# A change to a kernel

A Trainium2 kernel in raw Bass. Each change is traced through the code before it is run; then its result is given, and at the end why.

## The inputs

From the reference program:

~~~python
D_MODEL = 1024
BATCH = 1
SEQ = 1024
DEPTH = 1
N_HEADS = 8
HEAD_DIM = 64
ATTN_WIDTH = N_HEADS * HEAD_DIM
IDX_HEADS = 8
IDX_DIM = 64
IDX_SCALE = (IDX_HEADS ** -0.5) * (IDX_DIM ** -0.5)
TOPK_MAX = 256
Q_BLOCK = 128
POOL_WINDOWS = (2, 4, 8, 16)
POOL_GROUPS = len(POOL_WINDOWS)
POOL_WIDTH = 512
POOL_GROUP_WIDTH = POOL_WIDTH // POOL_GROUPS
N_BRANCHES = 2
D_FF = -(-8 * D_MODEL // (3 * 256)) * 256
RMS_EPS = 1e-6
NEG_BIG = -1e30
IN_COLS = (ATTN_WIDTH, HEAD_DIM, HEAD_DIM, IDX_HEADS * IDX_DIM, IDX_DIM, IDX_HEADS,
           POOL_WIDTH, N_BRANCHES * D_MODEL)
D_IN = int(sum(IN_COLS))
IN_SPLITS = [int(c) for c in np.cumsum(IN_COLS)[:-1]]
kernel_name = "hybrid_dsa_pool_gated_block"
_drawn_inputs = setup_inputs
def setup_inputs(seed: int = 0) -> dict:
    key = jax.random.key(seed)
    ks = jax.random.split(key, 16)
    f32 = jnp.float32
    def w(k, shape, fan_in):
        return jax.random.normal(k, shape, f32) * (fan_in ** -0.5)
    def gain(k, shape):
        return 1.0 + 0.02 * jax.random.normal(k, shape, f32)
    L = DEPTH
    return {
        "x": jax.random.normal(ks[0], (BATCH, SEQ, D_MODEL), f32),
        "norm_mix": gain(ks[1], (L, D_MODEL)),
        "w_in": w(ks[2], (L, D_MODEL, D_IN), D_MODEL),
        "q_norm": gain(ks[3], (L, HEAD_DIM)),
        "k_norm": gain(ks[4], (L, HEAD_DIM)),
        "w_pool_group": w(ks[5], (L, POOL_GROUPS, POOL_GROUP_WIDTH, POOL_GROUP_WIDTH), POOL_GROUP_WIDTH),
        "pool_scale": gain(ks[6], (L, POOL_WIDTH)),
        "w_branch_attn": w(ks[7], (L, ATTN_WIDTH, D_MODEL), ATTN_WIDTH),
        "w_branch_pool": w(ks[8], (L, POOL_WIDTH, D_MODEL), POOL_WIDTH),
        "w_out": w(ks[9], (L, D_MODEL, D_MODEL), D_MODEL),
        "norm_ffn": gain(ks[10], (L, D_MODEL)),
        "w_ffn_gate": w(ks[11], (L, D_MODEL, D_FF), D_MODEL),
        "w_ffn_up": w(ks[12], (L, D_MODEL, D_FF), D_MODEL),
        "w_ffn_down": w(ks[13], (L, D_FF, D_MODEL), D_FF),
    }
def setup_inputs(seed=0):
    import zlib
    import numpy as np
    out = dict(_drawn_inputs(seed))
    spreads = {}
    factors = {'q_norm': 8.0, 'k_norm': 8.0, 'pool_scale': 5.833, 'norm_ffn': 4.348}
    for name, (base, spread) in spreads.items():
        noise = np.random.default_rng([zlib.crc32(name.encode()), seed]).standard_normal(out[name].shape)
        drawn = base * np.exp(spread * noise) if base else spread * noise
        out[name] = __import__('jax').numpy.asarray(drawn.astype(out[name].dtype))
    for name, factor in factors.items():
        out[name] = (out[name] * factor).astype(out[name].dtype)
    return out
~~~

## The kernel

This version passes the check below. Parts that the changes do not touch are left out, as marked.

~~~python
from contextlib import ExitStack
import concourse.bass as bass
from concourse import mybir
F32 = mybir.dt.float32
F32R = mybir.dt.float32r
F16 = mybir.dt.float16
I32 = mybir.dt.int32
U8 = mybir.dt.uint8
ALU = mybir.AluOpType
ACT = mybir.ActivationFunctionType
AX = mybir.AxisListType
P = 128
HALF = 512
SLOT = 1024
RMS_EPS = 1e-6
TOPK_MAX = 256
POOL_WINDOWS = (2, 4, 8, 16)
PAD = max(POOL_WINDOWS)
MASKED = -3.0e38
PENALTY = -1e30
class Block:
    def __init__(self, products, at, i=0, step=0):
        self.slot = at % 2
        self.n = at + step * i
        self.turn = at // 2 + (step // 2) * i
        self.first = at < 2 and step == 0
        self.freed = None if self.first else products[at - 1] + step * i
def hybrid_block(nc, x, norm_mix, w_in, q_norm, k_norm, w_pool_group, pool_scale, w_branch_attn,
                 w_branch_pool, w_out, norm_ffn, w_ffn_gate, w_ffn_up, w_ffn_down, out):
    _, S, D = x.shape
    HD = q_norm.shape[1]
    AW = w_branch_attn.shape[1]
    NH = AW // HD
    PW = w_branch_pool.shape[1]
    G = PW // P
    F = w_ffn_gate.shape[2]
    IH = (w_in.shape[2] - AW - 2 * HD - HD - PW - 2 * D) // (HD + 1)
    NT, KD, KA, KP, NF = S // P, D // P, AW // P, PW // P, F // P
    KEEP = min(TOPK_MAX, S // 4)
    T0 = KEEP // P
    NS = NT - T0
    IDX_SCALE = (IH ** -0.5) * (HD ** -0.5)
    SLOPES = [2.0 ** (-8.0 * (h + 1) / NH) for h in range(NH)]
    assert (S, D, HD, NH, IH, G) == (1024, 1024, 64, 8, 8, 4) and NF % 2 == 0
    C_Q, C_KV, C_QI = 0, AW, AW + 2 * HD
    C_KI = C_QI + IH * HD
    C_U = C_KI + HD + IH
    C_GA = C_U + PW
    C_GP = C_GA + D
# ... lines 50 to 56 left out
    plan = []
# ... lines 58 to 75 left out
    at = {(kind, k): n for n, (kind, k, _, _) in enumerate(plan)}
    N_UP = len(plan)
    N_DN = N_UP + 2 * NF
    DR = NF // 2
    N_ALL = N_DN + 2 * DR
    PRODUCTS = [0]
    for n in range(N_ALL):
        PRODUCTS.append(PRODUCTS[-1] + (plan[n][3] if n < N_UP else 1))
    N_QI = PRODUCTS[at["kv", 0]]
    QI_ORDER = [(0, 0), (1, 0), (0, 1), (1, 1), (2, 0), (2, 1), (3, 0), (3, 1)]
    FIRST_SUM = [sum(k + 2 for k in range(g)) + 1 for g in range(G)]
    PRODUCTS[1] = 3
    def product(kind, k, part=0):
        return PRODUCTS[at[kind, k]] + part + 1
    def pooled_in(g):
        return g % 2
    def block(n, i=0, step=0):
        return Block(PRODUCTS, n, i, step)
    ATT = [(t, h) for t in range(NT) for h in range(NH)]
    QH = range(T0, NT)
    IDX = [(t, h) for t in QH for h in range(IH)]
    slots = []
    tied = {}
    for n in range(at["kv", 0], at["ba", 0]):
        kind, k = plan[n][:2]
        for q in range(2 if kind == "bp" else 4):
            if kind in ("kv", "q") and q in (1, 3):
                tied.setdefault(len(slots) + 1, []).append(("turn", kind, k, q // 2))
            if kind == "u" and q == 3:
                e = len(slots)
                tied.setdefault(e + 1, []).append(("window", k))
                tied.setdefault(e + 5, []).insert(0, ("pooled", k))
                tied.setdefault(e + 6, []).append(("mix", k, 0))
                tied.setdefault(e + 7, []).append(("mix", k, 1))
                if k == G - 1:
                    start_att = e + 9
            slots.append((n, q, []))
    n_stream = len(slots)
    us_pe = us_dve = 0.0
    idx = att = turned = prepped = 0
    TOP_BIT = 30
    search = [("sign",)] + [("bit", b) for b in range(TOP_BIT, -1, -1)] + [("select", t) for t in QH]
    found = 0
    s = 0
    while s < n_stream or att < len(ATT) + 3 or turned < NT:
        if s >= n_stream:
            slots.append((None, 0, []))
        side = slots[s][2]
        us_pe += 2.6 if s < n_stream else 0.5
        side.extend(tied.get(s, []))
        while idx < len(IDX) and us_dve < us_pe + 1:
            t, h = IDX[idx]
            side.append(("idx", idx))
            us_pe += 4 * (t + 1) * P / 2400
            us_dve = max(us_dve, us_pe) + (t + 1) * P / 960 + 0.1
            idx += 1
        if s == start_att:
            side += [("knorm",), ("qnorm", 0)]
        if s == start_att + 1:
            side += [("kturn", 0), ("qscale", 0)]
        if s == start_att + 2:
            side += [("kturn", 1), ("qturn", 0)]
        if s > start_att + 2 and att < len(ATT) + 3:
            i = att
            t, h = ATT[i] if i < len(ATT) else (NT, i - len(ATT))
            ready = t < T0 or t == NT or found >= TOP_BIT + 3 + t - T0
            if ready and (us_dve < us_pe + 3 or s >= n_stream):
                if h == 0 and t < T0:
                    side.append(("dist", t))
                    us_dve += 0.2
                if h == 2 and t:
                    side.append(("attend", t - 1))
                    us_dve += 0.8
                if i < len(ATT) + 2:
                    side.append(("att", i))
                    us_pe += 5 * (t + 1) * P / 2400
                    us_dve = max(us_dve, us_pe - 1) + 1.55 * (t + 1) * P / 960 + 0.4
                if t + 1 < NT:
                    side += {2: [("qnorm", t + 1)], 4: [("qscale", t + 1)], 5: [("qturn", t + 1)]}.get(h, [])
                    us_dve += {2: 0.6, 4: 0.6, 5: 1.3}.get(h, 0)
                att += 1
        if s > n_stream and turned < NT and att > NH * (turned + 1) + 2:
            side.append(("aturn", turned))
            us_dve += 0.6
            us_pe += 0.4
            turned += 1
        if idx == len(IDX):
            while found < len(search) and us_dve < us_pe + 1:
                side.append(search[found])
                if search[found][0] == "select":
                    us_dve += 8 * (search[found][1] + 1) * P / 960 + 0.5
                else:
                    us_dve += sum(P * (t + 1) for t in QH) / 1920 + 1.0
                found += 1
        if s >= n_stream:
            us_pe = max(us_pe, us_dve - 1)
        s += 1
    with ExitStack() as ctx:
        def sem(name):
            return ctx.enter_context(nc.semaphore(name))
        BASE = (nc.sbuf_base + 63) // 64 * 64
        KB = 1024
        A_CONST = BASE
        A_G = A_CONST + 512 + 2 * KB
        A_STAGE = A_G + 4 * KB
        A_R2 = A_STAGE + 24 * KB
        A_R1 = A_R2 + 64 * KB
        A_SC = A_R1 + 40 * KB
        SC_AT = [0] * NT
# ... lines 185 to 189 left out
        A_WORK = A_R3 + 28 * KB
        A_D01 = A_WORK + 16 * KB
        A_GB = A_D01 + 4 * 3 * P
        A_RANK = A_GB + 8 * KB
        A_SMALL = A_RANK + 2 * KB
        small = [A_SMALL]
        def sb(name, shape, dt, offset):
            return nc.alloc_sbuf_tensor_at(name, shape, dt, offset=offset)
        def tiny(name, n, dt=F32):
            a = sb(name, [P, n], dt, small[0])
            small[0] += (4 * n + 31) // 32 * 32
            return a
# ... lines 202 to 207 left out
        h_hi = sb("h_hi", [P, KD, S], F32R, A_R2)
        h_lo = sb("h_lo", [P, KD, S], F32R, A_R2 + 32 * KB)
# ... lines 210 to 218 left out
        KW = HD + IH
# ... lines 220 to 225 left out
        PADDED = 4 * (PAD + S)
# ... lines 227 to 234 left out
        pt_hi = sb("pt_hi", [P, KP, S], F32R, A_R1)
        pt_lo = sb("pt_lo", [P, KP, S], F32R, A_R1 + 16 * KB)
        gate = sb("gate", [P, 2, HALF], F32, A_GB)
        bp = sb("bp", [P, 2, HALF], F32, A_GB + 4 * KB)
# ... lines 239 to 253 left out
        g_attn = sb("g_attn", [P, KD, S], F32, A_R2 + 32 * KB)
# ... lines 255 to 291 left out
        ps = ctx.enter_context(nc.psum_tensor("ps", [P, 8, HALF], F32))
        ga_dram = nc.dram_tensor("ga_scratch", [P, KD, S], F32, kind="Internal").ap()
        mp_dram = nc.dram_tensor("mp_scratch", [P, KD, S], F32, kind="Internal").ap()
        x2_dram = nc.dram_tensor("x2_scratch", [P, NT, D], F32, kind="Internal").ap()
        def pair(b):
            return ps[:, b:b + 2, :].rearrange("p b n -> p (b n)")
        raw_landed = [sem("raw_landed0"), sem("raw_landed1")]
        hi_done, lo_done, products = sem("hi_done"), sem("lo_done"), sem("products")
# ... lines 300 to 320 left out
        ga_stored = [sem("ga_stored0"), sem("ga_stored1")]
# ... lines 322 to 324 left out
        qs_done, qt_done, qh_done, ql_done = sem("qs_done"), sem("qt_done"), sem("qh_done"), sem("ql_done")
        pen_done, dist_done, bias_done = sem("pen_done"), sem("dist_done"), sem("bias_done")
        qk_done, lg_done, nm_done, ex_done = sem("qk_done"), sem("lg_done"), sem("nm_done"), sem("ex_done")
        tp_done, pt_done, pv_done = sem("tp_done"), sem("pt_done"), sem("pv_done")
        ri_done, an_done, at_done, ah_done, al_done = (sem("ri_done"), sem("an_done"), sem("at_done"),
                                                       sem("ah_done"), sem("al_done"))
        ga_loaded, mp_loaded, x_loaded, gain2_in = sem("ga_loaded"), sem("mp_loaded"), sem("x_loaded"), sem("gain2_in")
        mg_done, mf_done, mh_done, ml_done = sem("mg_done"), sem("mf_done"), sem("mh_done"), sem("ml_done")
        x2_done, x2_stored, x2_loaded = sem("x2_done"), sem("x2_stored"), sem("x2_loaded")
        sq2_done, ms2_done, rs2_done = sem("sq2_done"), sem("ms2_done"), sem("rs2_done")
        xn2_done, tr2_done, xh2_done, xl2_done = sem("xn2_done"), sem("tr2_done"), sem("xh2_done"), sem("xl2_done")
        silu_done, act_done = sem("silu_done"), sem("act_done")
        ach_done, acl_done, ac_used = sem("ach_done"), sem("acl_done"), sem("ac_used")
        y_done, y_stored = sem("y_done"), sem("y_stored")
        engines = ctx.enter_context(nc.Block())
        def score_tile(t):
            return scores[:, SC_AT[t]:SC_AT[t] + (t + 1) * P]
        def dist_tile(t):
            return score_tile(t) if t >= T0 else dist01[:, t * P:(2 * t + 1) * P]
        def wait_evac(eng, kind, k, half):
            eng.wait_ge(evac, product(kind, k, half) - N_QI)
        def load(sp, b, src):
            if not b.first:
                sp.wait_ge(hi_done, b.n - 1)
                sp.wait_ge(lo_done, b.n - 1)
            c, n = src.shape[1], src.shape[2]
            dst = raw[:, b.slot, 0:c * n].rearrange("p (c n) -> p c n", c=c)
            sp.dma_start(dst, src).then_inc(raw_landed[b.slot], 16)
        def load_gate_up(sp, i):
            for b in range(2):
                for k, w in enumerate((w_g, w_u)):
                    f = 2 * i + b
                    cols = slice(f * P, (f + 1) * P) if isinstance(f, int) else bass.ds(f * P, P)
                    load(sp, block(N_UP + 2 * b + k, i, 4), w[:, :, cols])
        def multiplied(eng, kind, k, part=0):
            eng.wait_ge(products, product(kind, k, part))
        def slot_free(eng, m, s):
            if s == 0:
                eng.wait_ge(ac_used, m)
            else:
                eng.wait_ge(products, PRODUCTS[N_DN] + m)
        @engines.sync
        def _(sp):
# ... lines 368 to 395 left out
        def _(pool):
            state = {"n": 0}
            def split_lo(b, width=SLOT):
                pool.wait_ge(hi_done, b.n + 1)
                pool.wait_ge(raw_landed[b.slot], 16 * (b.turn + 1))
                if not b.first:
                    pool.wait_ge(products, b.freed)
                pool.tensor_tensor(w_lo[:, b.slot, :width], raw[:, b.slot, :width],
                                   w_hi[:, b.slot, :width].bitcast(F32), ALU.subtract).then_inc(lo_done, 1)
            def lo_until(n):
                while state["n"] < n:
                    k = state["n"]
                    src = plan[k][2] if k < N_UP else None
                    split_lo(block(k), src.shape[1] * src.shape[2] if src is not None else SLOT)
                    state["n"] += 1
# ... lines 411 to 417 left out
            pool.affine_select(out=ident[:], in_=ident[:], compare_op=ALU.not_equal, fill=1.0, base=0,
                               pattern=[[-1, P]], channel_multiplier=1).then_inc(ident_ready, 1)
            def rstd(k, n, sums, means, out_, ready, m_done, r_done, count):
                pool.wait_ge(ready, k)
                pool.tensor_scalar(means, sums, 1.0 / count, RMS_EPS, ALU.mult, ALU.add).then_inc(m_done, 1)
                pool.wait_ge(m_done, k)
                pool.tensor_tensor(out_, means, minus_half[:, 0:n], ALU.pow).then_inc(r_done, 1)
            def future(tile, t, fill, signal):
                diag = tile[:, t * P:(t + 1) * P]
                pool.affine_select(out=diag, in_=diag, compare_op=ALU.is_ge, fill=fill, base=0,
                                   pattern=[[-1, P]], channel_multiplier=1).then_inc(signal, 1)
# ... lines 429 to 434 left out
                    lo_until(2)
            lo_until(at["kv", 0] + 2)
            sums = 0
            for n, q, side in slots:
                if n is not None and q == 0:
                    lo_until(n + 2)
                if n is not None and q == 1 and plan[n][0] == "bp":
                    j = plan[n][1]
                    for half in range(2):
                        wait_evac(pool, "bp", j, half)
                        pool.tensor_tensor(bp[:, half, :], bp[:, half, :], gate[:, half, :],
                                           ALU.mult).then_inc(mp_done, 1)
                for what, *arg in side:
# ... lines 448 to 451 left out
                    elif what == "window":
                        g = arg[0]
                        w = POOL_WINDOWS[g]
                        if g == 0:
                            pool.wait_ge(acc_done, len(IDX))
                            for buf in (u_pad, win[0], win[1]):
                                pool.memset(buf[:, 0:PAD], 0.0).then_inc(pads, 1)
# ... lines 459 to 517 left out
        def _(act):
            state = {"n": 0}
            def split_hi(b, width=SLOT):
                act.wait_ge(raw_landed[b.slot], 16 * (b.turn + 1))
                if not b.first:
                    act.wait_ge(products, b.freed)
                    act.wait_ge(lo_done, b.n - 1)
                act.activation(w_hi[:, b.slot, :width], raw[:, b.slot, :width], ACT.Copy).then_inc(hi_done, 1)
            def hi_until(n):
                while state["n"] < n:
                    k = state["n"]
                    src = plan[k][2] if k < N_UP else None
                    split_hi(block(k), src.shape[1] * src.shape[2] if src is not None else SLOT)
                    state["n"] += 1
# ... lines 532 to 538 left out
            def indexer_keys(half):
                act.wait_ge(ki_done, half + 1)
                cols = slice(half * HALF, (half + 1) * HALF)
                for o in range(2):
                    act.activation(ki_hi[o * HD:(o + 1) * HD, cols], ps[0:HD, 2 + half, :], ACT.Copy).then_inc(kih_done, 1)
                act.activation(wi_t[HD:KW, cols], ps[HD:KW, 2 + half, :], ACT.Copy, scale=IDX_SCALE).then_inc(wit_done, 1)
            def indexer_queries(u):
                act.wait_ge(products, u + 1)
                b, half = QI_ORDER[u]
                cols = slice(half * HALF, (half + 1) * HALF)
                act.activation(qi[0:HD, 2 * b, cols], ps[0:HD, u % 2, :], ACT.Copy).then_inc(qih_done, 1)
                act.activation(qi[HD:P, 2 * b + 1, cols], ps[HD:P, u % 2, :], ACT.Copy).then_inc(qih_done, 1)
# ... lines 551 to 581 left out
            def q_squares(t):
                if t == 0:
                    act.wait_ge(nat_done, 2 * (KA + 1))
                else:
                    act.wait_ge(qss_done, t)
                act.activation(q_sq[:], q_nat[:, t, :], ACT.Square).then_inc(qsq_done, 1)
            def q_hi(t):
                act.wait_ge(qt_done, t + 1)
                if t == 0:
                    act.wait_ge(gq_ready, 1)
                for o in range(2):
                    rows = slice(o * HD, (o + 1) * HD)
                    act.activation(q_st[rows, t % 2, o::2, :], ps[rows, 7, :].rearrange("p (c n) -> p c n", c=NH // 2),
                                   ACT.Copy, scale=gq[rows, :]).then_inc(qh_done, 1)
            def softmax_exp(i):
                t, h = ATT[i]
                W = (t + 1) * P
                act.wait_ge(nm_done, i + 1)
                if h == 0 and t >= 2:
                    act.wait_ge(ri_done, t - 1)
                k = (t % 2) * NH + h
                act.activation(probs[:, i % 2, :W], probs[:, i % 2, :W], ACT.Exp, bias=neg_max[:, i % 2:i % 2 + 1],
                               accum_out=row_sum[:, k:k + 1]).then_inc(ex_done, 1)
            def probs_out(i):
                t, h = ATT[i]
                W = (t + 1) * P
                act.wait_ge(tp_done, i + 1)
                if i >= 2:
                    act.wait_ge(pv_done, i - 1)
                act.activation(probs_t[:, i % 2, :W], pair(4)[:, :W], ACT.Copy).then_inc(pt_done, 1)
            def stream_out(kind, k, half):
                multiplied(act, kind, k, half)
                src = ps[:, half, :]
                cols = slice(half * HALF, (half + 1) * HALF)
                if kind in ("kv", "q"):
                    u = 2 * (k + 1) + half if kind == "q" else half
                    if u >= 2:
                        act.wait_ge(turned_up, u - 1)
                    act.activation(nat_t[:, half, :], src, ACT.Copy).then_inc(evac, 1)
                elif kind == "u":
                    if k == 0 and half == 0:
                        act.wait_ge(acc_done, len(IDX))
                        act.wait_ge(is_done, len(IDX))
                    if k >= 1:
                        act.wait_ge(win_done, FIRST_SUM[k - 1])
                    if k >= 2:
                        act.wait_ge(plf_done, k - 1)
                    act.activation(u_raw[:, k % 2, cols], src, ACT.Copy).then_inc(u_copied, 1)
                    act.activation(u_pad[:, PAD + half * HALF:PAD + (half + 1) * HALF], src, ACT.Copy,
                                   scale=1.0 / POOL_WINDOWS[k]).then_inc(evac, 1)
                elif kind == "gp":
                    if k:
                        act.wait_ge(mp_done, 2 * (k - 1) + half + 1)
                    else:
                        act.wait_ge(ga_stored[half], 16)
                    act.activation(gate[:, half, :], src, ACT.Sigmoid).then_inc(evac, 1)
                elif kind == "bp":
                    if k:
                        act.wait_ge(mp_stored[half], 16 * k)
                    act.activation(bp[:, half, :], src, ACT.Copy).then_inc(evac, 1)
                elif kind == "ga":
                    if k >= 1:
                        act.wait_ge(mp_done, 2 * KD - 1 + half)
                        act.wait_ge(ga_stored[half], 16 * k)
                    act.activation(gate[:, half, :], src, ACT.Sigmoid).then_inc(evac, 1)
                    wait_evac(act, "ga", k, half)
                    act.dma_start(ga_dram[:, k, cols], gate[:, half, :]).then_inc(ga_stored[half], 16)
            for n, q, side in slots:
                if n is not None:
                    kind, k = plan[n][:2]
                    if kind == "ga" and q == 0 and k == 1:
                        for half in range(2):
                            act.wait_ge(mp_done, 2 * (KD - 1) + half + 1)
                            act.dma_start(mp_dram[:, KD - 1, half * HALF:(half + 1) * HALF],
                                          bp[:, half, :]).then_inc(mp_stored[half], 16)
                    if kind == "gp" and q == 0 and k:
                        for half in range(2):
                            act.wait_ge(mp_done, 2 * (k - 1) + half + 1)
                            act.dma_start(mp_dram[:, k - 1, half * HALF:(half + 1) * HALF],
                                          bp[:, half, :]).then_inc(mp_stored[half], 16)
                    if q == 0:
                        hi_until(n + 2)
                    if kind == "bp":
                        stream_out(kind, k, q)
                    elif q % 2:
                        stream_out(kind, k, q // 2)
                    if n == at["ba", 0] - 1 and q == 3:
                        for half in range(2):
                            act.wait_ge(mp_stored[half], 16 * KD)
                            act.wait_ge(ga_stored[half], 16 * KD)
                        act.dma_start(g_attn[:], ga_dram).then_inc(ga_loaded, 16)
                        act.dma_start(m_pool[:], mp_dram).then_inc(mp_loaded, 16)
                for what, *arg in side:
                    if what == "turn":
                        kind, k, half = arg
                        u = 2 * (k + 1) + half if kind == "q" else half
                        act.wait_ge(turned_up, u + 1)
# ... lines 679 to 681 left out
                    elif what == "idx":
                        i = arg[0]
                        t, h = IDX[i]
                        W = (t + 1) * P
# ... lines 686 to 730 left out
            act.wait_ge(at_done, NT)
            act.dma_start(gain[:], norm_ffn.broadcast_to([P, D])).then_inc(gain2_in, 16)
            hi_until(at["ba", 0] + 2)
            for j in range(KD):
# ... lines 735 to 738 left out
            act.wait_ge(mf_done, KD)
            act.dma_start(x2[:], x[0].rearrange("(t p) d -> p t d", p=P)).then_inc(x_loaded, 16)
            hi_until(N_UP)
            for t in range(NT + 1):
# ... lines 743 to 757 left out
            def gate_up(i):
                for b in range(2):
                    split_hi(block(N_UP + 2 + 2 * b, i, 4))
                    act.wait_ge(products, PRODUCTS[N_UP] + 4 * i + 2 * b + 1)
                    if not isinstance(i, int):
                        act.wait_ge(act_done, 2 * i + b - 1)
                    act.activation(silu[:, b, :], pair(4 * b), ACT.Silu).then_inc(silu_done, 1)
                    split_hi(block(N_UP + 3 + 2 * b, i, 4))
# ... lines 766 to 769 left out
            def act_hi_split(m, f, s, first=False):
                if not first:
                    slot_free(act, m, s)
                    act.wait_ge(acl_done, 2 * m + s - 1)
                src = act_t[:, f, :] if isinstance(f, int) else act_t[:, bass.ds(f, 1), :].rearrange("p o n -> p (o n)")
                act.activation(ac_hi[:, s, :], src, ACT.Copy).then_inc(ach_done, 1)
            act.wait_ge(act_done, NF)
            act.wait_ge(products, PRODUCTS[N_DN])
            act.wait_ge(x2_stored, 16 * NT)
            act.dma_start(x2b[:], x2_dram).then_inc(x2_loaded, 16)
            act_hi_split(0, 0, 0, True)
            act_hi_split(0, 1, 1, True)
            def step(m, f, nxt):
                act_hi_split(m, f, 0)
                if nxt is not None:
                    split_hi(nxt)
                act_hi_split(m, f + 1, 1)
# ... lines 787 to 796 left out
        def _(pe):
            def three(dst, s_hi, s_lo, m_hi_, m_lo_, first, last):
                nc.tensor.matmul(dst, s_hi, m_hi_, start=first, stop=False)
                nc.tensor.matmul(dst, s_hi, m_lo_, start=False, stop=False)
                return nc.tensor.matmul(dst, s_lo, m_hi_, start=False, stop=last)
            def ready(b):
                pe.wait_ge(hi_done, b.n + 1)
                pe.wait_ge(lo_done, b.n + 1)
            def views(b, chunks):
                return (w_hi[:, b.slot, :].rearrange("p (c n) -> p c n", c=chunks),
                        w_lo[:, b.slot, :].rearrange("p (c n) -> p c n", c=chunks))
            def by_half(b, half, bank, hi, lo, chunks=None, width=KD):
                wh, wl = (a[:, b.slot, 0:width * P].rearrange("p (c n) -> p c n", c=width) for a in (w_hi, w_lo))
                cols = slice(half * HALF, (half + 1) * HALF)
                for c in chunks if chunks is not None else range(width):
                    last = three(ps[:, bank, :], wh[:, c, :], wl[:, c, :], hi[:, c, cols], lo[:, c, cols],
                                 c == 0, c == width - 1)
                return last
            def by_column(b, bank, hi, lo):
                for half in range(2):
                    last = by_half(b, half, bank + half, hi, lo)
                return last
            def by_branch(b, bank, k, hi, lo):
                wh, wl = views(b, KA)
                for half in range(2):
                    cols = slice(half * HALF, (half + 1) * HALF)
                    for c in range(KA):
                        last = three(ps[:, bank + half, :], wh[:, c, k * P:(k + 1) * P], wl[:, c, k * P:(k + 1) * P],
                                     hi[:, c, cols], lo[:, c, cols], c == 0, c == KA - 1)
                return last
            def turn(t, src, bank):
                for c in range(KD):
                    last = nc.tensor.transpose(pair(bank)[:, c * P:(c + 1) * P], src[:, c * P:(c + 1) * P], ident[:])
                return last
            def turn_x(t):
                pe.wait_ge(xn_done, t + 1)
                if t >= 2:
                    pe.wait_ge(xl_done, t - 1)
                turn(t, xn[:, t % 2, :], 4 + 2 * (t % 2)).then_inc(tr_done, 1)
            def normed(half):
                pe.wait_ge(xh_done, NT // 2 * (half + 1))
                pe.wait_ge(xl_done, NT // 2 * (half + 1))
            def keys_and_weights(half):
                normed(half)
                pe.wait_ge(kwl_done, 1)
                cols = slice(half * HALF, (half + 1) * HALF)
                for c in range(KD):
                    last = three(ps[0:KW, 2 + half, :], kw_hi[:, c, :], kw_lo[:, c, :], h_hi[:, c, cols],
                                 h_lo[:, c, cols], c == 0, c == KD - 1)
                last.then_inc(ki_done, 1)
            def queries(u):
                b, half = QI_ORDER[u]
                normed(half)
                ready(block(at["qi", b]))
                if u >= 2:
                    pe.wait_ge(qil_done, 2 * (u - 1))
                by_half(block(at["qi", b]), half, u % 2, h_hi, h_lo).then_inc(products, 1)
            pe.wait_ge(ident_ready, 1)
            for t in range(4):
# ... lines 856 to 873 left out
            def bank_7(*readers):
                for signal, count in seven["readers"]:
                    pe.wait_ge(signal, count)
                seven["readers"] = readers
            seven = {"readers": ()}
            def qk(i):
                t, h = ATT[i]
                W = (t + 1) * P
                if i == 0:
                    pe.wait_ge(relu_done, len(IDX))
                    pe.wait_ge(kh_done, 2)
                    pe.wait_ge(kl_done, 2)
# ... lines 886 to 897 left out
            def turn_probs(i):
                t, h = ATT[i]
                pe.wait_ge(ex_done, i + 1)
                if i:
                    pe.wait_ge(pt_done, i)
                for k in range(t + 1):
                    last = nc.tensor.transpose(pair(4)[:, k * P:(k + 1) * P], probs[:, i % 2, k * P:(k + 1) * P],
                                               ident[:])
                last.then_inc(tp_done, 1)
            def pv(i):
                t, h = ATT[i]
                pe.wait_ge(pt_done, i + 1)
                if i == 0:
                    pe.wait_ge(nat_done, 2 * (KA + 1))
                elif h == 0:
                    pe.wait_ge(an_done, t)
                for k in range(t + 1):
                    last = nc.tensor.matmul(ps[:, 6, h * HD:(h + 1) * HD], probs_t[:, i % 2, k * P:(k + 1) * P],
                                            kv_nat[:, k, HD:2 * HD], start=(k == 0), stop=(k == t))
                last.then_inc(pv_done, 1)
            unit = 0
            for n, q, side in slots:
                if n is not None:
                    kind, k = plan[n][:2]
                    half = q if kind == "bp" else q // 2
                    begins = kind == "bp" or q % 2 == 0
                    if q == 0:
                        ready(block(n))
                    if kind == "bp" and k == 0 and q == 0:
                        pe.wait_ge(pth_done, 2 * G)
                        pe.wait_ge(ptl_done, 2 * G)
                    if begins:
                        if unit < 2:
                            pe.wait_ge(qil_done, 2 * (N_QI - 1 + unit))
                        else:
                            pe.wait_ge(evac, unit - 1)
                        unit += 1
                    if kind == "bp":
                        by_half(block(n), half, half, pt_hi, pt_lo, width=KP).then_inc(products, 1)
                    elif begins:
                        by_half(block(n), half, half, h_hi, h_lo, range(KD // 2))
                    else:
                        by_half(block(n), half, half, h_hi, h_lo, range(KD // 2, KD)).then_inc(products, 1)
                for what, *arg in side:
                    if what == "turn":
                        kind, k, half = arg
                        u = 2 * (k + 1) + half if kind == "q" else half
                        wait_evac(pe, kind, k, half)
                        if u:
# ... lines 947 to 953 left out
                    elif what == "idx":
# ... lines 955 to 962 left out
                        W = (t + 1) * P
# ... lines 964 to 1004 left out
                    elif what == "aturn":
# ... lines 1006 to 1011 left out
                        last.then_inc(at_done, 1)
            pe.wait_ge(evac, PRODUCTS[at["ba", 0]] - N_QI)
            pe.wait_ge(al_done, NT)
            pe.wait_ge(ah_done, NT)
            for j in range(KD):
                b = block(at["ba", j // 2])
                ready(b)
                if j >= 4:
                    pe.wait_ge(mg_done, j - 3)
                by_branch(b, 2 * (j % 4), j % 2, a_hi, a_lo).then_inc(products, 1)
            def by_token(b, m, hi, lo, first, last_block, free=None):
                wh, wl = views(b, 2)
                for c in range(2):
                    for t in range(NT):
                        if free is not None and first and c == 0:
                            pe.wait_ge(free, t + 1)
                        rows = slice(t * P, (t + 1) * P)
                        last = three(ps[:, t, :], hi[:, 2 * m + c, rows], lo[:, 2 * m + c, rows], wh[:, c, :],
                                     wl[:, c, :], first and c == 0, last_block and c == 1)
                return last
# ... lines 1032 to 1034 left out
            for j in range(2):
                for m in range(KD // 2):
                    b = block(at["wo", 4 * j + m])
                    ready(b)
                    by_token(b, m, m_hi, m_lo, m == 0, m == KD // 2 - 1, x2_done if j else None).then_inc(products, 1)
            for t in range(NT):
                pe.wait_ge(xn2_done, t + 1)
                if t >= 2:
                    pe.wait_ge(xl2_done, t - 1)
                turn(t, xn2[:, t % 2, :], 4 + 2 * (t % 2)).then_inc(tr2_done, 1)
            pe.wait_ge(xl2_done, NT)
            pe.wait_ge(xh2_done, NT)
            def gate_up(i):
                for b in range(2):
                    if not isinstance(i, int):
                        pe.wait_ge(act_done, 2 * i + b - 1)
                    for k in range(2):
                        blk = block(N_UP + 2 * b + k, i, 4)
                        ready(blk)
                        by_column(blk, 4 * b + 2 * k, h2_hi, h2_lo).then_inc(products, 1)
            gate_up(0)
            with pe.Fori(1, NF // 2) as i:
# ... lines 1057 to 1080 left out
        def _(dve):
            def minus(dst, a, b):
                return nc.vector.tensor_tensor(dst, a, b, ALU.subtract)
# ... lines 1084 to 1090 left out
            def indexer_keys(half):
                cols = slice(half * HALF, (half + 1) * HALF)
                dve.wait_ge(kih_done, 2 * half + 2)
                dve.wait_ge(wit_done, half + 1)
                for o in range(2):
                    minus(ki_lo[o * HD:(o + 1) * HD, cols], ps[0:HD, 2 + half, :],
                          ki_hi[0:HD, cols].bitcast(F32)).then_inc(kil_done, 1)
            def indexer_queries(u):
                b, half = QI_ORDER[u]
                cols = slice(half * HALF, (half + 1) * HALF)
                dve.wait_ge(qih_done, 2 * u + 1)
                minus(qi[HD:P, 2 * b, cols], ps[0:HD, u % 2, :], qi[0:HD, 2 * b, cols].bitcast(F32)).then_inc(qil_done, 1)
                dve.wait_ge(qih_done, 2 * u + 2)
                minus(qi[0:HD, 2 * b + 1, cols], ps[HD:P, u % 2, :],
                      qi[HD:P, 2 * b + 1, cols].bitcast(F32)).then_inc(qil_done, 1)
# ... lines 1106 to 1136 left out
            def score_sum(i):
                t, h = IDX[i]
                dve.wait_ge(relu_done, i + 1)
                w = w_idx[:, t * IH + h:t * IH + h + 1]
                s = score_tile(t)
                r = relu[:, i % 3, :(t + 1) * P]
                if h == 0:
                    nc.vector.tensor_scalar(s, r, w, None, ALU.mult).then_inc(acc_done, 1)
                else:
                    dve.wait_ge(acc_done, i)
                    nc.vector.scalar_tensor_tensor(s, r, w, s, ALU.mult, ALU.add).then_inc(acc_done, 1)
            def count_reached(i, k, value, compare, into):
                if i >= 2:
                    dve.wait_ge(counted, i - 1)
                nc.vector.tensor_scalar(reached[:, i % 2, :(T0 + k + 1) * P], score_tile(T0 + k), value, 0.0,
                                        compare, ALU.add, accum_out=into[:, k:k + 1]).then_inc(counted, 1)
            def search_sign():
                dve.wait_ge(masked, NS)
                for k in range(NS):
                    count_reached(k, k, 0.0, ALU.is_ge, counts)
                dve.wait_ge(counted, NS)
                dve.wait_ge(bits_ready, TOP_BIT + 1)
                nc.vector.tensor_scalar(flips[:], counts[:], float(KEEP), -1.0, ALU.is_lt,
                                        ALU.mult).then_inc(flips_done, 1)
                dve.wait_ge(flips_done, 1)
                nc.vector.tensor_tensor(threshold[:], flips[:], bit_value[:, TOP_BIT:].broadcast_to([P, NS]),
                                        ALU.bitwise_xor).then_inc(threshold_done, 1)
# ... lines 1164 to 1178 left out
            def select(t):
# ... lines 1180 to 1189 left out
                nc.vector.tensor_scalar(above[:, k:k + 1], above[:, k:k + 1], -1.0, float(KEEP), ALU.mult,
                                        ALU.add).then_inc(select_step, 1)
                nc.vector.tensor_scalar(r, s, v, None, ALU.is_equal).then_inc(select_step, 1)
                dve.wait_ge(select_step, step + 2)
                nc.vector.tensor_tensor_scan(r, r, r, 0.0, ALU.add, ALU.max).then_inc(select_step, 1)
                dve.wait_ge(select_step, step + 3)
                nc.vector.tensor_scalar(r, r, above[:, k:k + 1], None, ALU.is_le).then_inc(select_step, 1)
                dve.wait_ge(select_step, step + 4)
                nc.vector.scalar_tensor_tensor(r, s, v, r, ALU.is_equal, ALU.mult).then_inc(select_step, 1)
# ... lines 1199 to 1203 left out
            def distances(t):
                nc.vector.tensor_scalar(dist_tile(t), key_minus_row[:, :(t + 1) * P], 1.0, None,
                                        ALU.mult).then_inc(dist_done, 1)
            def logits(i):
                t, h = ATT[i]
                W = (t + 1) * P
# ... lines 1210 to 1292 left out
                    elif what == "aturn":
                        t = arg[0]
                        dve.wait_ge(ah_done, t + 1)
                        tile = slice(t * P, (t + 1) * P)
                        minus(a_lo[:, :, tile], ps[:, 7, :].rearrange("p (c n) -> p c n", c=KA),
                              a_hi[:, :, tile].bitcast(F32)).then_inc(al_done, 1)
            dve.wait_ge(ga_loaded, 16)
            dve.wait_ge(mp_loaded, 16)
            for j in range(KD):
                multiplied(dve, "ba", j // 2, j % 2)
                if j >= 2:
                    dve.wait_ge(ml_done, j - 1)
                nc.vector.tensor_tensor(m_f[:, j % 2, :], pair(2 * (j % 4)), g_attn[:, j, :], ALU.mult).then_inc(mg_done, 1)
                dve.wait_ge(mg_done, j + 1)
                nc.vector.tensor_tensor(m_f[:, j % 2, :], m_f[:, j % 2, :], m_pool[:, j, :], ALU.add).then_inc(mf_done, 1)
            dve.wait_ge(x_loaded, 16)
            for j in range(2):
                multiplied(dve, "wo", 4 * j + 3)
                for t in range(NT):
                    cols = slice(j * HALF, (j + 1) * HALF)
                    nc.vector.tensor_tensor(x2[:, t, cols], ps[:, t, :], x2[:, t, cols], ALU.add).then_inc(x2_done, 1)
            dve.wait_ge(gain2_in, 16)
            dve.wait_ge(x2_done, 2 * NT)
            for t in range(NT + 1):
# ... lines 1317 to 1330 left out
            def gate_up(i):
                for b in range(2):
                    f = 2 * i + b
                    dve.wait_ge(silu_done, f + 1)
                    dve.wait_ge(products, PRODUCTS[N_UP] + 4 * i + 2 * b + 2)
                    dst = act_t[:, f, :] if isinstance(f, int) else act_t[:, bass.ds(f, 1), :].rearrange("p o n -> p (o n)")
                    nc.vector.tensor_tensor(dst, pair(4 * b + 2), silu[:, b, :], ALU.mult).then_inc(act_done, 1)
# ... lines 1338 to 1340 left out
            def act_lo(m, f, s, first=False):
                dve.wait_ge(ach_done, 2 * m + s + 1)
                if not first:
                    slot_free(dve, m, s)
                src = act_t[:, f, :] if isinstance(f, int) else act_t[:, bass.ds(f, 1), :].rearrange("p o n -> p (o n)")
                minus(ac_lo[:, s, :], src, ac_hi[:, s, :].bitcast(F32)).then_inc(acl_done, 1)
            dve.wait_ge(act_done, NF)
            dve.wait_ge(products, PRODUCTS[N_DN])
            act_lo(0, 0, 0, True)
            act_lo(0, 1, 1, True)
            for j in range(2):
# ... lines 1352 to 1354 left out
                if j == 0:
                    act_lo(DR, 0, 0)
                    act_lo(DR, 1, 1)
                    dve.wait_ge(x2_loaded, 16)
                dve.wait_ge(products, PRODUCTS[N_DN] + DR * (j + 1))
                for t in range(NT):
                    if j:
# ... lines 1362 to 1364 left out
_INS = ["x", "norm_mix", "w_in", "q_norm", "k_norm", "w_pool_group", "pool_scale", "w_branch_attn",
        "w_branch_pool", "w_out", "norm_ffn", "w_ffn_gate", "w_ffn_up", "w_ffn_down"]
_OUTS = [((1, 1024, 1024), "float32")]
def kernel(**inputs):
# ... lines 1369 to 1374 left out
    for name in _INS:
        a = _np.ascontiguousarray(inputs[name])
        arrays[f"in_{name}_dram"] = a
        args.append(nc.dram_tensor(f"in_{name}_dram", a.shape, _mybir.dt.from_np(a.dtype), kind="ExternalInput").ap())
    for i, (shape, dtype) in enumerate(_OUTS):
        dt = _mybir.dt.from_np(_np.dtype(dtype))
        args.append(nc.dram_tensor(f"out_{i}_dram", shape, dt, kind="ExternalOutput").ap())
# ... lines 1382 to 1386 left out
~~~

## The check

Each version is built for the chip and then run in the instruction-level simulator with its race detector on. The run must end, and the outputs must be finite and agree with the reference within bounds. A version can fail by a data race, a semaphore race, a deadlock, NaN or inf, wrong values, a read of memory that it has not written, or a refusal by the build. The simulator fills memory that was never written with NaN and refuses most reads of bytes that still belong to an earlier tile.

## Change 1, to the kernel above

~~~diff
--- before.py
+++ after.py
@@ -126,7 +126,7 @@
         while idx < len(IDX) and us_dve < us_pe + 1:
             t, h = IDX[idx]
             side.append(("idx", idx))
-            us_pe += 4 * (t + 1) * P / 2400
+            us_pe += 2 * (t + 1) * P / 2400
             us_dve = max(us_dve, us_pe) + (t + 1) * P / 960 + 0.1
             idx += 1
         if s == start_att:
@@ -148,7 +148,7 @@
                     us_dve += 0.8
                 if i < len(ATT) + 2:
                     side.append(("att", i))
-                    us_pe += 5 * (t + 1) * P / 2400
+                    us_pe += 6 * (t + 1) * P / 2400
                     us_dve = max(us_dve, us_pe - 1) + 1.55 * (t + 1) * P / 960 + 0.4
                 if t + 1 < NT:
                     side += {2: [("qnorm", t + 1)], 4: [("qscale", t + 1)], 5: [("qturn", t + 1)]}.get(h, [])
@@ -163,9 +163,9 @@
             while found < len(search) and us_dve < us_pe + 1:
                 side.append(search[found])
                 if search[found][0] == "select":
-                    us_dve += 8 * (search[found][1] + 1) * P / 960 + 0.5
+                    us_dve += 7 * (search[found][1] + 1) * P / 960 + 0.5
                 else:
-                    us_dve += sum(P * (t + 1) for t in QH) / 1920 + 1.0
+                    us_dve += sum(P * (t + 1) for t in QH) / 960 + 1.35
                 found += 1
         if s >= n_stream:
             us_pe = max(us_pe, us_dve - 1)
@@ -328,7 +328,8 @@
         tp_done, pt_done, pv_done = sem("tp_done"), sem("pt_done"), sem("pv_done")
         ri_done, an_done, at_done, ah_done, al_done = (sem("ri_done"), sem("an_done"), sem("at_done"),
                                                        sem("ah_done"), sem("al_done"))
-        ga_loaded, mp_loaded, x_loaded, gain2_in = sem("ga_loaded"), sem("mp_loaded"), sem("x_loaded"), sem("gain2_in")
+        ga_loaded = [sem(f"ga_loaded{j}") for j in range(KD)]
+        mp_loaded, x_loaded, gain2_in = sem("mp_loaded"), sem("x_loaded"), sem("gain2_in")
         mg_done, mf_done, mh_done, ml_done = sem("mg_done"), sem("mf_done"), sem("mh_done"), sem("ml_done")
         x2_done, x2_stored, x2_loaded = sem("x2_done"), sem("x2_stored"), sem("x2_loaded")
         sq2_done, ms2_done, rs2_done = sem("sq2_done"), sem("ms2_done"), sem("rs2_done")
@@ -667,9 +668,12 @@
                         stream_out(kind, k, q // 2)
                     if n == at["ba", 0] - 1 and q == 3:
                         for half in range(2):
+                            act.wait_ge(ga_stored[half], 16 * KD)
+                        for j in range(KD):
+                            act.dma_start(g_attn[:, j, :], ga_dram[:, j, :]).then_inc(ga_loaded[j], 16)
+                    if n == at["ga", 2] and q == 0:
+                        for half in range(2):
                             act.wait_ge(mp_stored[half], 16 * KD)
-                            act.wait_ge(ga_stored[half], 16 * KD)
-                        act.dma_start(g_attn[:], ga_dram).then_inc(ga_loaded, 16)
                         act.dma_start(m_pool[:], mp_dram).then_inc(mp_loaded, 16)
                 for what, *arg in side:
                     if what == "turn":
@@ -1296,10 +1300,10 @@
                         tile = slice(t * P, (t + 1) * P)
                         minus(a_lo[:, :, tile], ps[:, 7, :].rearrange("p (c n) -> p c n", c=KA),
                               a_hi[:, :, tile].bitcast(F32)).then_inc(al_done, 1)
-            dve.wait_ge(ga_loaded, 16)
             dve.wait_ge(mp_loaded, 16)
             for j in range(KD):
                 multiplied(dve, "ba", j // 2, j % 2)
+                dve.wait_ge(ga_loaded[j], 16)
                 if j >= 2:
                     dve.wait_ge(ml_done, j - 1)
                 nc.vector.tensor_tensor(m_f[:, j % 2, :], pair(2 * (j % 4)), g_attn[:, j, :], ALU.mult).then_inc(mg_done, 1)
~~~

### Trace

1. Hunks in order.
 - Cost model, "idx": `us_pe += 4 * ...` becomes `2 * ...`. It steers which slot's `side` list receives each of the 48 IDX items.
 - Cost model, "att": 5 becomes 6. It steers the placement of the attention steps.
 - Cost model, search: the select factor goes from 8 to 7, and the bit step from `/ 1920 + 1.0` to `/ 960 + 1.35`.
 - Semaphores: `ga_loaded` becomes a list of KD = 8.
 - ACT loads: one `g_attn` DMA becomes eight, one per j. The `m_pool` load and its `mp_stored` wait move from the end of the last "ga" block to the start of `at["ga", 2]`.
 - DVE: one `ga_loaded` wait becomes one wait per j.

2. The first hunk changes only Python numbers, but those numbers decide program order on every engine that walks `slots`. Question: does any consumer need all IDX items emitted before a fixed slot? Yes. In `stream_out` for "u": `if k == 0 and half == 0: act.wait_ge(acc_done, len(IDX))`. QH = range(2, 8) and IH = 8, so len(IDX) = 48. `score_sum` increments `acc_done` once per item after `dve.wait_ge(relu_done, i + 1)`. So all 48 items must be able to run before ACT passes slot u0, q = 1.

3. Old placement, to calibrate. Put x = t + 1. PE cost is 0.2133x; DVE cost is 0.1333x + 0.1. PE grows faster than DVE, so after each item us_dve = us_pe + 0.1333x + 0.1. The loop continues while that gap is below 1, which holds for x = 3..6 (gap 0.5 to 0.9). All 32 items with t = 2..5 go into slot 0, and so does the first x = 7 item (gap 1.033, stop). The remaining 15 items go one per slot, in slots 1 to 15. The last item is in slot 15.

4. New placement. PE cost is 0.1067x, DVE cost the same as before. Each further item in a slot now widens the gap by 0.0267x + 0.1. At each new slot us_pe gains 2.6, so the first item starts from a gap of 0.1333x + 0.1.
 - x = 3: gaps 0.50, 0.68, 0.86, 1.04, so four per slot: slots 0 and 1.
 - x = 4: 0.633, 0.84, 1.047, so three per slot: slots 2 and 3 take six. Slot 4 takes the last two (0.84) and one x = 5 item (1.073).
 - x = 5, seven left: 0.767, 1.0, so two per slot: slots 5, 6, 7. Slot 8 takes the last one and one x = 6 item (1.027).
 - x = 6, seven left: 0.9, 1.16, so two per slot: slots 9, 10, 11. Slot 12 takes the last one and one x = 7 item (1.187).
 - x = 7, seven left: 1.033, one per slot: slots 13 to 19.
 - x = 8: 1.167, one per slot: slots 20 to 27.
 The exact 1.0 at x = 5 may round below 1 and admit a third item in some slots. That moves the end earlier by about a slot, to 26, no further than that matters, because x = 7 and x = 8 still need one slot each for about 15 items. Nothing else adds to us_pe or us_dve in these slots: search needs `idx == len(IDX)`, and attention needs s > start_att.

5. Where is u0? The `plan` construction is left out, so its position is bounded from the printed waits.
 - The kinds that enter `slots` are kv, q, u, ga, gp and bp. `nat_done, 2 * (KA + 1)` gives one kv and four q blocks, four slots each.
 - "ga" with k >= 1 waits `mp_done, 2 * KD - 1 + half`, and "gp" with k >= 1 waits `mp_done`. Both therefore come after bp blocks.
 - bp0 on PE waits `pth_done, 2 * G`, and the last "mix" is tied to e + 7, where e is u3's q = 3 slot. PE issues a slot's matmuls before its side list, so bp0 is at e + 8 or later. At least seven slots, which is two 4-slot blocks, lie between u3 and bp0.
 - The only blocks that can lie before bp0 besides the u blocks are kv, four q, ga0 and gp0: seven blocks, 28 slots. With at least two of them after u3, at most five precede u0.
 So u0 starts at slot 20 at the latest, and its first half is evacuated by ACT at slot 21 at the latest. The old end, slot 15, fits before that; the new end, slot 26 or 27, does not.

6. Follow ACT at slot 21. For odd q it runs `stream_out(kind, k, q // 2)` before `for what, *arg in side`. It reaches `act.wait_ge(acc_done, 48)`. The items emitted through slot 20's side lists number 40 + 1 = 41 (42 or so with the rounding). ACT's own "idx" branch for the rest lies in slots 21 to 27, behind this wait. The body of that branch is partly left out, so it is worth asking whether another engine could finish the items without ACT.

7. PE closes that question. PE's blocks begin with `pe.wait_ge(evac, unit - 1)`. With kv and q before it, u0's halves are units 10 and 11, and u1's first half at slot 24 is unit 12, waiting for evac >= 11. The eleventh `evac` increment comes from u0's half 0 on ACT, which is after the blocked wait. So PE cannot pass the start of slot 24, and the "idx" work on PE in slots 24 to 26 or 27 never issues. `relu_done` for those items cannot come, DVE's `score_sum` cannot raise `acc_done` to 48, and ACT never moves. The cycle is ACT (acc_done) to DVE (relu_done) to the PE items to evac to ACT. An earlier u0 only leaves more items behind it. The Trainium skill names an unsatisfiable set of semaphore waits as a first cause of a hang.

8. The attention and search costs act only after idx completes or start_att, so they cannot undo this. They need no further count.

9. `ga_loaded[j]`: each DMA adds 16 to its own semaphore, and DVE waits 16 before reading `g_attn[:, j, :]`. The issue point stays after `stream_out("ga", 7, 1)`, which waits for the last product that reads `h_lo`, under `g_attn`. One semaphore per load also avoids the mixed counts that the Trainium skill warns of for DMAs in flight on a shared semaphore. This part is sound.

10. `m_pool` at `at["ga", 2]`: the final `mp_dram` stores are issued at ("ga", 1), q = 0, and `mp_stored[half] >= 16 * KD` is waited before the load, so the DRAM contents are ready. The address of `m_pool` is left out; whether an earlier load would overlap live bytes cannot be settled. It would come long after slot 21 in any case.

11. Weighing: the memory questions are later and unsettled. The deadlock at u0's evacuation follows from the emitted program order on every schedule. Expected: the run stops with ACT waiting for `acc_done` = 48 while the last IDX items sit behind that wait.

Verdict before the run: it deadlocks (chance of passing: 4 in 100).

### Result

The version deadlocked.

~~~text
DeadlockException: Deadlock detected!
simulate(): machine quiescent with 13 timeline(s) still parked — deadlock:
  Core 0: ACT waits for DVE, DVE waits for ACT.
  The program has branches, so an instruction said to be still to come may never run.
  Core 0: ACT is stuck at I-1299 (EventSemaphore, just before kernel.py:630): acc_done (Sem136) is 41 and must be >= 48. DVE I-7945 (TensorScalarPtr, kernel.py:1151) would add 1, but comes 1 instruction after I-7944, where DVE is stuck; 6 more instructions would add to it.
  Core 0: DVE is stuck at I-7944 (EventSemaphore, just before kernel.py:1151): relu_done (Sem135) is 41 and must be >= 42. ACT I-1304 (Activation, kernel.py:693) would add 1, but comes 4 instructions after I-1299, where ACT is stuck; 6 more instructions would add to it.
  Core 0: PL is stuck at I-599 (EventSemaphore, just before kernel.py:404): hi_done (Sem102) is 11 and must be >= 12. ACT I-1317 (Activation, kernel.py:526) would add 1, but comes 12 instructions after I-1299, where ACT is stuck; 53 more instructions would add to it.
  Core 0: SP is stuck at I-193 (EventSemaphore, just before kernel.py:353): hi_done (Sem102) is 11 and must be >= 12. ACT I-1317 (Activation, kernel.py:526
~~~

## Trying a fix

Steps 4 to 7 found it. ACT's `acc_done` 41 against 48 is step 6's count through slot 20; DVE's `relu_done` 41 needs ACT's later item. The halved "idx" cost set it off. A repair must flush remaining items into u0's first slot; the cost can stay.

~~~diff
--- before.py
+++ after.py
@@ -124,5 +124,5 @@
         us_pe += 2.6 if s < n_stream else 0.5
         side.extend(tied.get(s, []))
-        while idx < len(IDX) and us_dve < us_pe + 1:
+        while idx < len(IDX) and (us_dve < us_pe + 1 or slots[s][:2] == (at["u", 0], 0)):
             t, h = IDX[idx]
             side.append(("idx", idx))
~~~

The last eight items now enter the side list of u0's q = 0, which PE, ACT and DVE traverse before ACT waits for 48 at q = 1. Many items in one slot already occurred in the passing kernel's slot 0. The larger search cost pushes attention later, and the earlier `m_pool` load at an address left out may overwrite live bytes; the deadlock hid both. Passing is somewhat more likely than not. Chance of passing: 62 in 100.

The patched version passed the check.

The run confirms that emitting the last eight items in u0's first slot breaks the cycle; the patched version was not run on a chip. The patch cures the fault and keeps the new charges, giving up only the spread of seven items over slots 21 to 27. "A repair must flush remaining items into u0's first slot" is too strong: any slot up to that one would do.

## Why change 1 failed

The rule, that a wait must not precede in one stream the work it depends on, comes from the code. Before the change no line enforced it: the charge of 4 only happened to place the last item in slot 15. The patched condition ties placement to u0 itself. A chip (not run) would hang as well: the Trainium skill gives unsatisfiable semaphore waits as a cause of hangs.

The trace in hindsight. The forecast was right. Steps 4 to 6 decided it: the result bears out the hand count through slot 20, which also settles the rounding doubt ("42 or so with the rounding") and the position of u0, bounded in step 5 because `plan` is left out.

Step 7 names a longer cycle than the one that the message reports: "The cycle is ACT (acc_done) to DVE (relu_done) to the PE items to evac to ACT." The message gives ACT and DVE waiting on each other: the next `relu_done` increment is ACT's own, behind the blocked wait. The wait for `evac` at slot 24 that step 7 traces is in the code too, but the deadlock does not need it.

Step 10 left the address of `m_pool` open, and the first result could not settle it. The patched version keeps the earlier load and passed, so the check found no overlap with live bytes there.

To carry over. When a change alters a build-time cost model that places work into slots, recount the slot of the last item and compare it with the first slot where an engine waits for all of them, especially when that same engine must issue part of that work later in its stream.
